# A change to a kernel

A Trainium2 kernel in Tile. Each change is traced through the code before it is run; then its result is given, and at the end why.

## The inputs

From the reference program:

~~~python
D_MODEL = 1024
BATCH = 1
SEQ = 256
DEPTH = 2
CTX_LEN = 256
GRID_W = 64
D_MIX = D_MODEL
EPS = 1e-6
F32 = jnp.float32
LRU_WIDTH = D_MIX // 4
LRU_HEADS = 4
LRU_HD = LRU_WIDTH // LRU_HEADS
CONV_W = 4
RG_C = 8.0
DA_WIDTH = D_MIX // 4
DA_HEADS = 4
DA_VD = DA_WIDTH // DA_HEADS
DA_QD = DA_VD // 2
ROPE_THETA = 10000.0
Q_BLOCK = 128
SG_WIDTH = D_MIX // 4
SG_HEADS = 4
SG_HD = SG_WIDTH // SG_HEADS
SG_CHUNK = 128
HG_WIDTH = D_MIX // 4
HG_HEADS = 4
HG_HD = HG_WIDTH // HG_HEADS
HG_CHUNK = 64
N_EXPERTS = 16
N_GROUPS = 4
EXP_PER_GROUP = N_EXPERTS // N_GROUPS
TOP_K = 2
D_EXPERT = 512
IN_COLS = 2 * LRU_WIDTH + 3 * DA_WIDTH + 2 * SG_WIDTH + 5 * HG_WIDTH
SPLITS = (2 * LRU_WIDTH, 2 * LRU_WIDTH + 3 * DA_WIDTH, 2 * LRU_WIDTH + 3 * DA_WIDTH + 2 * SG_WIDTH)
kernel_name = 'hybrid_parallel_heads_diffusion_block'
~~~

The reference program's inputs, by name, type and shape:

~~~text
x: float32 [1, 256, 1024]
c: float32 [1, 1024]
ctx: float32 [1, 256, 1024]
c_ctx: float32 [1024]
w_ada: float32 [2, 1024, 6144]
b_ada: float32 [2, 6144]
norm1_g: float32 [2, 1024]
norm2_g: float32 [2, 1024]
w_in: float32 [2, 1024, 3072]
w_out: float32 [2, 1024, 1024]
lru_conv_w: float32 [2, 4, 256]
lru_conv_b: float32 [2, 256]
lru_wr: float32 [2, 2, 4, 64, 64]
lru_br: float32 [2, 2, 256]
lru_wi: float32 [2, 2, 4, 64, 64]
lru_bi: float32 [2, 2, 256]
lru_lam: float32 [2, 2, 256]
da_lam: float32 [2, 4, 32]
da_subln_g: float32 [2, 64]
sg_norm_g: float32 [2, 256]
sg_w: float32 [2, 4, 128, 128]
sg_b: float32 [2, 4, 128]
hg_lb: float32 [2, 2, 256]
hg_norm_g: float32 [2, 256]
router_w: float32 [1024, 16]
router_b: float32 [16]
moe_w1: float32 [2, 16, 1024, 512]
moe_w3: float32 [2, 16, 1024, 512]
moe_w2: float32 [2, 16, 512, 1024]
final_norm_g: float32 [1024]
~~~

## The kernel

This version passes the check below. Parts that the changes do not touch are left out, as marked.

~~~python
import math
from itertools import chain
from contextlib import ExitStack, contextmanager
import numpy as np
import concourse.bass as bass
import concourse.tile as tile
from concourse import mybir
F32 = mybir.dt.float32
F32R = mybir.dt.float32r
BF16 = mybir.dt.bfloat16
I32 = mybir.dt.int32
U8 = mybir.dt.uint8
# ... lines 13 to 15 left out
P = 128
D = 1024
KB = D // P
L = 2
NE = 16
EPS = 1e-6
BIG = 8192.0
_M = dict(Q=2, vi=4)
BUFS = dict(
    M0=_M,
    M1=_M,
    R0=dict(raw2=5),
    R1=dict(raw2=7),
    E0=dict(gt=2, a2=2, sh=2, x=4, xs=1, w2=2, t=2),
    E1=dict(gt=1, a2=1, sh=1, x=2, xs=1, w2=1, t=2),
    X0=dict(xg=3, s1=2, y=2, raw3=2),
    X1=dict(xg=2, s1=2, raw3=2),
    C=dict(mk=1, x=4, xs=4, full=2),
)
NRAW = 3
USE = [(0, j) for j in range(4)] + [p for e in range(1, NE) for p in ((e, 0), (e - 1, 4), (e - 1, 5), (e, 1), (e, 2), (e, 3))]
USE += [(NE - 1, 4), (NE - 1, 5)]
RESERVE = (8, 8)
ADA_SLACK = (-1.0, 1.0)
PR = (60, 60)
LATE = 0
EARLY = 3
GH = (1, 3)
KORD = ((4, 5, 6, 7, 2, 3, 0, 1), (0, 1, 6, 7, 4, 5, 2, 3))
SLOTS = (32, 32)
NPRE = 3
NPP = 3
# ... lines 48 to 57 stand in the diff
NONE = 1 << 16
_C0 = dict(xa=0, ga=256, q=512, k=768, av=1024, u=1280, sv=1536, hq=1792, ffw=2048, fbw=2304, hi=2560, hg=2816)
def _win_groups(l):
    blk = {}
    for h in range(4):
        blk["hf", h] = [_C0[n] + 64 * h + j for n in ("ffw", "fbw") for j in range(64)]
    for n in ("hq", "k", "q", "xa", "ga", "u"):
        for b in range(2):
            blk[n, b] = [_C0[n] + 128 * b + j for j in range(128)]
    r = lambda n: list(range(_C0[n], _C0[n] + 256))
    out = []
    for g in ORDER[l]:
        if isinstance(g, str):
            out.append((g, r("hi") + r("av") if g == "iv" else r("hg") + r("sv")))
        else:
            out.append((g, blk[g[0]] + blk[g[1]]))
# ... lines 74 to 106 left out
def _cst_layout():
    o = 0
    for name, n in [("ident", 128), ("sel", 2), ("w4", 4), ("w16", 16), ("e16", 16), ("pt", 8),
# ... lines 110 to 115 left out
def _constants():
    c = np.zeros((P, NCST), np.float32)
    put = lambda n, a: c.__setitem__((slice(None), slice(CST[n][0], CST[n][0] + CST[n][1])), a)
    put("ident", np.eye(P))
# ... lines 120 to 139 left out
    for l in range(L):
        order = np.argsort([-n for n in SLOT[l][STAT:]], kind="stable")
        rk = np.full(16, -1)
        rk[STAT + order] = np.arange(NE - STAT)
        put(("rk", l), rk[None, :])
        put(("cap", l), np.array(SLOT[l])[None, :])
        put(("at", l), np.array(TILE[l][:NE])[None, :])
    pt = np.zeros((P, 4, 2))
    pt[:, :, 0] = np.arange(P)[:, None]
    pt[:, :, 1] = 128 * np.arange(4)[None, :] - BIG
    put("pt", pt.reshape(P, 8))
# ... lines 151 to 154 left out
    for lev in range(7):
        m = 1 << lev
        nb = 64 // m
        for w in range(2):
            tt = (np.arange(nb)[:, None] * 2 * m + (m if w == 0 else 0) + np.arange(m)[None, :]).reshape(-1)
# ... lines 160 to 165 left out
def pack(i):
# ... lines 167 to 171 left out
    w0 = i["w_ada"][:, :, :2048].reshape(L, KB, P, 2, KB, P)
    a["wad0"] = np.ascontiguousarray(w0.transpose(0, 4, 2, 1, 3, 5)).reshape(L, KB, P, 2048)
# ... lines 174 to 194 left out
    wm = np.zeros((L * NE, 6, P, 4, 512), f)
    for n, w in ((0, "moe_w1"), (2, "moe_w3")):
        wm[:, n:n + 2] = i[w].reshape(L * NE, 2, 4, P, 512).transpose(0, 1, 3, 2, 4)
    wm[:, 4:6] = i["moe_w2"].reshape(L * NE, 4, P, 2, 512).transpose(0, 3, 2, 1, 4)
    a["wmoe"] = wm.reshape(L * NE * 6, P, 2048)
# ... lines 200 to 266 left out
            c = max(n, 64) / 2400 * (out.ap[0][1] / 128 if kw.get("tile_position") else 1)
# ... lines 268 to 328 left out
class Kern:
    def __init__(self, tc, I, out, ctx):
        self.clk = Clocks()
        self.tc, self.nc, self.I, self.out = tc, Timed(tc.nc, self.clk), I, out
        self.count = {}
        pool = lambda n, b, **k: ctx.enter_context(tc.tile_pool(name=n, bufs=b, **k))
        self.cp = pool("const", 1)
# ... lines 336 to 361 left out
    def psmm(self):
        return self.psum(self.mmp, "mm", 2)
    def pstp(self):
        return self.psum(self.tpp, "tp", 2)
    def pssc(self):
        return self.psum(self.scp, "sc", 3)
    def pg(self, tag, *shape, dt=F32):
        return self.pgp.tile([P, *shape], dt, tag=tag, name=self.nm(tag), bufs=BUFS[self.scope][tag])
    def act(self, tag, dt):
        return self.ac.tile([P, 512], dt, tag=tag, name=self.nm(tag))
# ... lines 372 to 374 left out
    def scoped(self, name):
        with self.tc.tile_pool(name=self.nm(name), bufs=1, reuse_waits="tile") as p:
            self.pgp, self.scope = p, name
            yield p
    def s(self, shape, tag, dt=F32, bufs=None):
        return self.sp.tile(shape, dt, tag=tag, name=self.nm(tag), **({"bufs": bufs} if bufs else {}))
    def sx(self, shape, tag, dt=F32, bufs=1):
        return self.pgp.tile(shape, dt, tag=tag, name=self.nm(tag), bufs=bufs)
    def stream(self):
        it = []
        for l in range(L):
            ws = [("w", l, j) for j in range(12)]
            ad = [("a", l, cg, k) for cg in (1, 2) for k in range(KB)]
            late = []
            if l == 0:
                a0 = [("a", 0, 0, k) for k in range(KB)]
                it += ws[:2] + a0
                ad += [("a", 1, 0, k) for k in range(KB)]
                ad, late = ad[:len(ad) - LATE], ad[len(ad) - LATE:]
            else:
                it += ws[:2] + ad[:EARLY]
                ad = ad[EARLY:]
            ws = ws[2:]
            rate = len(ad) / len(ws)
            n = 0.0
            for w in ws:
                n += rate
                it.append(w)
                while n >= 1 and ad:
                    it.append(ad.pop(0))
# ... lines 405 to 410 left out
        self.pos = {k: n for n, k in enumerate(it)}
        self.ring = [n for n, k in enumerate(it) if k and (k[0] != "x" or k[2] >= BUFS[f"R{k[1]}"]["raw2"])]
        self.rank = {n: r for r, n in enumerate(self.ring)}
        self.cons, self.tiles, self.lp, self.gate_open = set(), {}, 0, 0
        self.aq = [k for k in it if k and k[0] == "a"]
    def wpos(self, l, e, j):
        return (l * NE + e) * 6 + j
    def nahead(self, l):
        return BUFS[f"R{l}"]["raw2"] + NRAW
    def pump(self):
        I = self.I
        while self.lp < len(self.items):
# ... lines 423 to 431 left out
            if k[0] == "x" and k[2] < BUFS[f"R{k[1]}"]["raw2"]:
                src = I["wmoe"][self.wpos(k[1], *USE[k[2]])]
                t = self.rp.tile([P, 2048], F32, tag="raw2", name=self.nm("raw"), bufs=BUFS[f"R{k[1]}"]["raw2"])
            else:
# ... lines 436 to 441 left out
                t = self.phys(self.rawp.tile([P, 2048], F32, tag="raw", name=self.nm("raw")), "raw", NRAW)
# ... lines 443 to 445 left out
            self.tiles[k] = t
# ... lines 447 to 452 left out
    def take(self, *k):
        assert k in self.tiles, k
        return self.tiles[k]
# ... lines 456 to 458 left out
    def load(self, src):
        if not self.pre:
            self.pre.append(self.fetch(src))
        return self.pre.pop(0)
    def fetch(self, src):
# ... lines 464 to 466 left out
        if r < n2:
            t = self.rp.tile([P, 2048], F32, tag="raw2", name=self.nm("raw"), bufs=n2)
        elif r < n2 + NRAW:
            t = self.rawp.tile([P, 2048], F32, tag="raw", name=self.nm("raw"))
        else:
            t = self.pg("raw3", 2048)
        i = self.nc.sync.dma_start(t, src)
        self.queue(i)
        if self.wait:
            self.tc.add_manual_dep(i.ins, self.wait.pop().ins.name, mybir.DependencyInfo(mybir.DependencyClass.Sync, mybir.DependencyReason.DATA),
                                   reason="first gather first")
        return t
    def split(self, ap, n=1024, after=None, eng=None):
# ... lines 480 to 482 left out
        if after is None:
            nc.scalar.copy(hi, ap)
        else:
            nc.scalar.activation(hi, ap, AF.Identity, bias=after)
        (eng or nc.vector).tensor_tensor(lo, ap, hi.bitcast(F32), op=ALU.subtract)
        return hi, lo
    def splitx(self, hi, lo, src, hi_eng="act"):
        nc = self.nc
        if hi_eng == "act":
            nc.scalar.copy(hi, src)
        else:
            nc.vector.tensor_copy(hi, src)
        nc.vector.tensor_tensor(lo, src, hi.bitcast(F32), op=ALU.subtract)
    def mm3(self, out, Lh, Ll, Rh, Rl, first, last):
# ... lines 497 to 499 left out
        self.last_mm = nc.tensor.matmul(out, lhsT=Ll, rhs=Rh, start=False, stop=last)
    def rsqrt(self, ms, n, tag):
# ... lines 502 to 509 left out
        for it in range(3):
            u = self.s([P, n], tag + "u")
            if n <= 2:
                for j in range(n):
                    c = slice(j, j + 1)
# ... lines 515 to 522 left out
    def rstd(self, ssq, n, dim, tag):
        ms = self.s([P, n], tag + "ms")
        self.nc.vector.tensor_scalar(ms, ssq, 1.0 / dim, EPS, op0=ALU.mult, op1=ALU.add)
        return self.rsqrt(ms, n, tag)
    def setup(self):
        nc, I, cp = self.nc, self.I, self.cp
        self.ncst = CST["rot"][0]
        self.cst = cp.tile([P, self.ncst], F32, name="cst")
        nc.sync.dma_start(self.cst[:, :130], I["cst"][:, :130])
        xt = {i: self.xload(i, I["tok"], nc.sync) for i in range(4)}
        self.pump()
        self.ident = self.C("ident")
        self.ones = cp.tile([P, P], F32, name="ones")
        nc.gpsimd.memset(self.ones, 1.0)
        self.ones_b = cp.tile([P, P], BF16, name="ones_b")
        nc.gpsimd.memset(self.ones_b, 1.0)
        self.bg = cp.tile([P, L, KB], F32, name="bg")
# ... lines 540 to 545 stand in the diff
        nc.scalar.activation(self.cT[:, :, 1], self.Pm("cc"), AF.Silu)
        lb = self.Pm("lb").rearrange("p (l h) -> p l h", l=L)
        self.lbv = cp.tile([P, 2, 4], F32, name="lbv")
        mxx = self.s([P, 4], "lbm")
        nc.vector.tensor_tensor(mxx, lb[:, 0], lb[:, 1], op=ALU.max)
        e = self.s([P, L, 4], "lbe")
        for l in range(L):
            nc.vector.tensor_tensor(e[:, l], lb[:, l], mxx, op=ALU.subtract)
        nc.scalar.activation(e, e, AF.Exp)
        sm = self.s([P, 4], "lbs")
        nc.vector.tensor_tensor(sm, e[:, 0], e[:, 1], op=ALU.add)
        rs = self.s([P, 4], "lbr")
        nc.vector.reciprocal(rs, sm)
        for l in range(L):
            nc.vector.tensor_tensor(e[:, l], e[:, l], rs, op=ALU.mult)
        nc.vector.tensor_tensor(sm, e[:, 0], e[:, 1], op=ALU.add)
        nc.vector.tensor_tensor(self.lbv[:, 0], sm, e[:, 0], op=ALU.subtract)
        nc.vector.tensor_scalar(self.lbv[:, 1], self.lbv[:, 0], -0.5, 0.5, op0=ALU.mult, op1=ALU.add)
        nc.vector.tensor_tensor(self.lbv[:, 0], self.lbv[:, 0], self.lbv[:, 1], op=ALU.add)
        self.sp4 = cp.tile([P, L, 4], F32, name="sp4")
        self.hb = cp.tile([P, L, 2, 4], F32, name="hb")
        self.lamv = cp.tile([P, L], F32, name="lamv")
        self.nsp4 = cp.tile([P, L, 4], F32, name="nsp4")
        for l in range(L):
# ... lines 570 to 593 left out
            for j, n in enumerate(("br", "bi")):
# ... lines 595 to 597 left out
        self.ybd = [self.dr.tile([512 - 256 * l, D], F32, name=f"ybd{l}") for l in range(L)]
        self.x1d = self.dr.tile([256, D], F32, name="x1d")
        self.sld = [self.dr.tile([P * (TILE[l][NE] + NXMAX), 2], I32, name=f"sld{l}") for l in range(L)]
        return xt
    def loads2(self):
        nc, I, cp = self.nc, self.I, self.cp
        mk = self.pg("mk", 1152)
        nc.sync.dma_start(mk, I["mk"])
        self.mk = cp.tile([P, 7, 2, 64], U8, name="mk")
        nc.gpsimd.tensor_copy(self.mk.rearrange("p a b c -> p (a b c)"), mk[:, 0:896])
        self.ub = cp.tile([P, P], BF16, name="ub")
        nc.gpsimd.tensor_copy(self.ub, mk[:, 896:1024])
        self.iota_b = cp.tile([P, P], BF16, name="iota_b")
        nc.gpsimd.tensor_copy(self.iota_b, mk[:, 1024:1152])
        nc.sync.dma_start(self.cst[:, 130:], I["cst"][:, 130:self.ncst])
        self.rb = cp.tile([P, 16], F32, name="rb")
# ... lines 614 to 616 left out
        self.rw = cp.tile([P, KB, 16], F32, name="rw")
# ... lines 618 to 620 left out
    def setup2(self):
        nc = self.nc
        none = self.sx([P, TILE[0][NE] + NXMAX, 2], "none", I32)
        nc.gpsimd.memset(none, NONE)
        for l in range(L):
            nc.gpsimd.dma_start(self.slv(l), none[:, :TILE[l][NE] + NXMAX])
        for l in range(L):
# ... lines 628 to 632 left out
            nc.vector.reduce_sum(sr, pr, axis=AX.X)
            nc.scalar.activation(sr, sr, AF.Exp)
            dd = self.s([P, 1], "dld")
            nc.vector.tensor_tensor(dd, sr[:, 0:1], sr[:, 1:2], op=ALU.subtract)
# ... lines 637 to 656 left out
    def rowsrc(self, name, n):
        r = self.I["row"]
        return bass.AP(tensor=r.tensor, offset=r.offset + ROW[name][0], ap=[[0, P], [1, n]])
    def ada_next(self):
# ... lines 661 to 664 left out
        _, l, cg, k = self.aq.pop(0)
        w = self.take("a", l, cg, k)
        if cg == 0:
            ps = self.adp.tile([P, 512], F32, tag="ad", name=self.nm("ad"))
            for kk in range(KB):
                j = kk % 4
                nc.tensor.matmul(ps[32 * j:32 * j + 32, 0:256], lhsT=self.cT[:, kk, :], rhs=w[:, kk * 256:kk * 256 + 256],
                                 start=(kk < 4), stop=(kk >= 4), skip_group_check=True, tile_position=(0, 32 * j))
            self.used("a", l, cg, k)
            bt = self.ac.tile([P, 512], F32, tag="md", name=self.nm("md"), bufs=1)
# ... lines 675 to 677 left out
        if k == 0:
            bt = self.adbt = self.ac.tile([P, 512], F32, tag="md", name=self.nm("md"), bufs=1)
# ... lines 680 to 688 left out
        ps = self.adps
        for j in range(4):
            nc.tensor.matmul(ps[32 * j:32 * j + 32, :], lhsT=self.cT[:, k, :], rhs=w[:, j * 512:(j + 1) * 512],
                             start=(k == 0), stop=(k == KB - 1), skip_group_check=True, tile_position=(0, 32 * j))
        self.used("a", l, cg, k)
        if k == KB - 1:
# ... lines 695 to 697 left out
        (l, k, ps, bt), self.adcol = self.adcol, None
# ... lines 699 to 708 left out
    def ada_end(self, l, cg, ps):
        nc, I = self.nc, self.I
        bt = self.adbt
        nc.vector.tensor_tensor(bt, ps, bt, op=ALU.add)
# ... lines 713 to 716 left out
        pt = self.pstp()
# ... lines 718 to 737 left out
    def ln1(self, l, xt):
# ... lines 739 to 772 left out
        for _ in range(l * EARLY):
            self.ada_next()
        for k in range(KB):
            pt = self.pstp()
# ... lines 777 to 787 left out
            for c in range(2):
                sl = slice(256, 512) if c == 0 else slice(0, 256)
                nc.scalar.activation(full[:, sl], pt[:, sl], AF.Identity, bias=self.mc[l, 0][:, k, c:c + 1],
                                     scale=self.mc[l, 1][:, k, c:c + 1])
# ... lines 792 to 796 left out
    def mix(self, l):
        self.l, self.ot = l, ((0, 1, 2, 3) if l == 0 else (2, 3))
        self.no, self.o0 = len(self.ot), self.ot[0] * P
        self.slot = {}
        self.own = [self.newslot(f"slot{j}") for j in range(SLOTS[l])]
        self.yt = [self.ac.tile([P, D], F32, tag="yf", name=self.nm("yf"), bufs=KB // 2) for _ in range(KB // 2)]
# ... lines 803 to 806 left out
        self.yf, self.have, self.v = {}, set(), {}
# ... lines 808 to 811 left out
        gens = [self.hg(h) for h in range(4)] + [self.stk(n, b) for b in range(2) for n in "kq"]
# ... lines 813 to 868 left out
        t = self.pgp.tile([P, 512], F32, tag=tag, name=self.nm("slot"))
        self.slot[t.name] = tag
# ... lines 871 to 882 left out
    def gemm(self):
        nc, I, l = self.nc, self.I, self.l
        groups, j = [], 0
        for g, _ in _win_groups(l):
# ... lines 887 to 902 left out
        def ada(last=False):
# ... lines 904 to 910 left out
        for g, js in groups:
# ... lines 912 to 942 left out
            else:
                name = g
                on = getattr(self, "on_" + name)
                tiles = (0, 1, 2, 3) if name == "iv" else self.ot
                for t in range(0, len(tiles), 2):
                    pair = tiles[t:t + 2]
                    ps = [self.psmm() for _ in pair]
                    last = t + 2 == len(tiles)
# ... lines 951 to 978 left out
    def parts(self, srcs):
        out = []
        for src in srcs:
            raw = self.take(*src)
# ... lines 983 to 990 left out
        nc.scalar.activation(f, ps, AF.Tanh, scale=0.5)
# ... lines 992 to 1004 left out
    def hg(self, h):
# ... lines 1006 to 1014 left out
        nc.scalar.activation(K, f, AF.Copy, scale=-1.0, bias=1.0)
# ... lines 1016 to 1018 left out
        ps = self.pssc()
# ... lines 1020 to 1028 left out
        for lev in range(7):
            m = 1 << lev
            nb, nblk, b0 = 64 // m, 256 // m, o0 // (2 * m)
# ... lines 1032 to 1062 left out
        pt = self.pstp()
# ... lines 1064 to 1077 left out
        for rows, order in ((slice(0, 64), (0, 1, 2, 3)), (slice(64, 128), (1, 0, 3, 2))):
# ... lines 1079 to 1102 left out
        return bass.AP(tensor=a.tensor, offset=a.offset, ap=[list(a.ap[0]), [b.offset - a.offset, 2]] + [list(x) for x in a.ap[1:]])
# ... lines 1104 to 1106 left out
    def gate(self):
# ... lines 1108 to 1132 left out
    def hgout(self, hp):
# ... lines 1134 to 1153 left out
        pt = self.pstp()
# ... lines 1155 to 1159 left out
    def on_k(self, b, ps, name="k"):
# ... lines 1161 to 1194 left out
    def att(self, b, hh):
# ... lines 1196 to 1203 left out
        for a, i in enumerate(self.ot):
# ... lines 1205 to 1231 left out
            pt = self.pstp()
# ... lines 1233 to 1249 left out
    def attn(self, b):
# ... lines 1251 to 1265 left out
        pt = self.pstp()
# ... lines 1267 to 1277 left out
    def lru(self, b):
# ... lines 1279 to 1321 left out
        for d in range(2):
# ... lines 1323 to 1325 left out
            for sl in (slice(0, 256), slice(256, 512)):
                nc.vector.tensor_tensor_scan(rev(h[:, sl]), rev(a[d][:, sl]), rev(iu[:, sl]), init, op0=ALU.mult, op1=ALU.add)
                last = sl.stop - 1 if d == 0 else sl.start
# ... lines 1329 to 1339 left out
    def sg(self, b):
# ... lines 1341 to 1347 left out
        for a in range(no):
            for hh in range(2):
                h = 2 * b + hh
                nc.tensor.matmul(pv[hh * 64:hh * 64 + 64, a * P:(a + 1) * P], lhsT=self.v["gz", ot[a]][:, 256 + h * 64:256 + h * 64 + 64],
                                 rhs=w[:, h * P:(h + 1) * P], start=True, stop=True, skip_group_check=True,
                                 tile_position=(0, hh * 64))
# ... lines 1354 to 1359 left out
    def wout(self, l, xsrc):
        nc, I = self.nc, self.I
# ... lines 1362 to 1369 left out
        yh, yl = {}, {}
# ... lines 1371 to 1402 left out
        def half(i, a, n):
# ... lines 1404 to 1406 left out
            pt = self.pstp()
# ... lines 1408 to 1416 left out
        def logits(i, a, n, t):
            for k in range(4):
                nc.tensor.matmul(pl[:, a * 16:a * 16 + 16], lhsT=t[:, k * P:(k + 1) * P], rhs=w2[1 if i < 2 else 0][:, 4 * n + k, :],
                                 start=(a == 0 and n == 0 and k == 0), stop=(a == len(ot) - 1 and n == 1 and k == 3),
                                 skip_group_check=True)
# ... lines 1422 to 1427 left out
        def norm(i, a):
            c = 1 if i < 2 else 0
            h = xt[i]
            last = i == ot[-1]
# ... lines 1432 to 1495 left out
    def route(self, l, NT):
# ... lines 1497 to 1509 left out
        nc.vector.reduce_max(gs, pairs, axis=AX.X)
# ... lines 1511 to 1516 left out
        nc.vector.reduce_max(gm, g4(gs), axis=AX.X)
# ... lines 1518 to 1521 left out
        nc.vector.reduce_max(km, g4(og), axis=AX.X)
# ... lines 1523 to 1546 left out
        for oh, t in ((oh1, t1), (oh2, t2)):
            tt(x, sc, oh, op=ALU.mult)
            nc.vector.reduce_sum(t, v4(x), axis=AX.X)
        tt(den, t1, t2, op=ALU.add)
        nc.vector.reciprocal(den, den)
        rec = self.rt["rec"]
        for k, t in enumerate((t1, t2)):
# ... lines 1554 to 1558 left out
        nd = NE - STAT
# ... lines 1560 to 1562 left out
        sel = self.rt["sel"] = f([P, nd, nd], "sel", BF16)
# ... lines 1564 to 1567 left out
        nc.vector.reduce_sum(rk, big, axis=AX.X)
        tt(sel, along(rk), down(self.C(("rk", l))[:, STAT:]), op=ALU.is_equal)
        nc.vector.memset(cap[:, 0:STAT], float(SLOT[l][0]))
        tt(big, sel.rearrange("p s e -> p e s"), along(self.C(("cap", l))[:, STAT:]), op=ALU.mult)
        nc.vector.reduce_sum(cap[:, STAT:], big, axis=AX.X)
        d, ext = f([P, 16], "key"), f([P, 16], "ext")
        tt(d, cnt, cap, op=ALU.subtract)
        nc.vector.tensor_scalar(ext, d, 0.0, None, op0=ALU.is_gt)
        for c in range(1, -(-(NT * P - min(SLOT[l])) // P)):
# ... lines 1577 to 1579 left out
        tt(exc, inc, ext, op=ALU.subtract)
        self.rt.update(inc=inc, exc=exc, cap=cap)
        nx = f([P, 1], "nx", I32)
        nc.vector.tensor_copy(nx, inc[:, 15:16])
        self.rt["nx"] = nx
        yield
        tt(big, sel, along(self.C("e16")[:, STAT:]), op=ALU.mult)
        idx = self.rt["idx"] = self.sx([P, nd], "wix", I32)
        nc.vector.reduce_sum(rk, big, axis=AX.X)
        nc.vector.tensor_copy(idx, rk)
        TT = TILE[l][NE] + NXMAX
        at = f([P, 16], "at")
        nc.vector.tensor_copy(at[:, 0:STAT], self.C(("at", l))[:, 0:STAT])
        tt(big, sel.rearrange("p s e -> p e s"), along(self.C(("at", l))[:, STAT:]), op=ALU.mult)
        nc.vector.reduce_sum(at[:, STAT:], big, axis=AX.X)
        more = f([P, 16], "key")
        nc.vector.scalar_tensor_tensor(more, exc, float(TILE[l][NE]), at, op0=ALU.add, op1=ALU.subtract)
        over, u = f([P, NT, 16], "ov"), f([P, NT, 16], "u")
        byt = lambda t: t[:, None, :].to_broadcast([P, NT, 16])
        XT = f([P, 2, 2, NT], "XT")
        tt(over, v4(pos), byt(cap), op=ALU.is_gt)
        for j, (step, base) in enumerate(((cap, None), (more, at))):
            tt(u, over, byt(step), op=ALU.mult)
            if j == 0:
                tt(u, v4(pos), u, op=ALU.subtract)
            else:
                tt(u, u, byt(base), op=ALU.add)
            w = over if j else f([P, NT, 16], "w")
            for k, oh in enumerate((oh1, oh2)):
                tt(w, u, v4(oh), op=ALU.mult)
                nc.vector.reduce_sum(XT[:, j, k], w, axis=AX.X)
        q, r = f([P, 2, NT], "q"), f([P, 2, NT], "r")
        nc.vector.tensor_scalar(q, XT[:, 0], 128.0, None, op0=ALU.is_gt)
        for c in range(2, NT):
# ... lines 1614 to 1616 left out
        ri = f([P, 2, NT], "ri", I32)
        nc.vector.tensor_scalar(ri, r, -float(TT), None, op0=ALU.add)
        puts = []
        for a in range(NT):
            for k in range(2):
                i = nc.gpsimd.indirect_dma_start(out=self.sld[l][:, :], in_=rec[:, a, k, :], in_offset=None,
                                                 out_offset=bass.IndirectOffsetOnAxis(ap=ri[:, k, a:a + 1], axis=0),
                                                 bounds_check=P * TT - 1, oob_is_err=False)
                for j in puts:
                    self.tc.declare_no_dep(i.ins, j.ins, reason="rows of other slots")
                puts.append(i)
        tab = self.rt["tab"] = f([P, TILE[l][NE], 2], "tab", I32)
        nc.gpsimd.dma_start(tab, self.slv(l)[:, 0:TILE[l][NE]])
# ... lines 1630 to 1634 left out
    def rowconst(self, l):
        nc = self.nc
        NT = len(self.otiles(l))
        f = lambda shape, tag, dt: self.rp.tile(shape, dt, tag="r" + tag, name=self.nm(tag), bufs=1)
        R, rec = f([P, NT, 2], "R", BF16), f([P, NT, 2, 2], "rec", I32)
        self.rt = dict(NT=NT, R=R, rec=rec)
        nc.gpsimd.tensor_copy(R, self.C("pt").rearrange("p (a e) -> p a e", e=2)[:, :NT])
        nc.gpsimd.tensor_copy(rec[:, :, :, 0], self.C("tok")[:, :NT, None].to_broadcast([P, NT, 2]))
    def first_slots(self, l):
        nc, rt = self.nc, self.rt
        NT = rt["NT"]
        nd = NE - STAT
        for tag, n, dt in (("src", STAT, I32), ("cnt", 16, F32), ("key", 16, F32), ("cap", 16, F32), ("big", nd * nd, F32), ("rke", 16, F32),
                           ("sel", nd * nd, BF16), ("ext", 16, F32), ("inc", 16, F32), ("exc", 16, F32), ("nx", 1, I32),
                           ("at", 16, F32), ("ov", 16 * NT, F32), ("u", 16 * NT, F32), ("w", 16 * NT, F32)):
            self.sx([P, n], "r" + tag, dt)
        src = self.sx([P, STAT], "rsrc", I32)
        ps = self.pstp()
        for e in range(STAT):
            for a in range(NT):
                c = a * 16 + e
                oh = self.sx([P, P], "oh", BF16, bufs=NT)
                nc.vector.tensor_scalar(oh, self.iota_b, rt["pos"][:, c:c + 1], None, op0=ALU.is_equal)
                for j in range(2):
                    nc.tensor.matmul(ps[:, e:e + 1], lhsT=oh, rhs=rt["R"][:, a, j:j + 1], start=(a + j == 0), stop=(a == NT - 1 and j == 1))
        i = nc.vector.tensor_scalar(src, ps[:, 0:STAT], BIG, None, op0=ALU.add)
        self.xgs = [self.pg("xg", D) for j in range(BUFS[self.scope]["xg"])]
        if l == 0:
            for _ in range(BUFS[self.scope]["y"]):
                self.pg("y", D)
        nc.gpsimd.memset(self.xgs[0], 0.0)
        xg = [self.gather(l, src[:, 0:1], m=SLOT[l][0])]
        with self.tc.issue_after(self.wait[0].ins):
            for t in self.xgs[1:]:
                nc.gpsimd.memset(t, 0.0)
                if len(xg) < STAT:
                    xg.append(self.gather(l, src[:, len(xg):len(xg) + 1], 1, m=SLOT[l][0]))
        self.zero0 = self.sx([P, 1], "z0")
        nc.vector.tensor_scalar(self.zero0, ps[:, 0:1], 0.0, None, op0=ALU.mult)
        return xg, i
    def extra_slots(self, l, i):
        nc, rt = self.nc, self.rt
# ... lines 1677 to 1679 left out
        j, se, sei = rt["j"], f([P, 1], "se"), f([P, 1], "sei", I32)
        nc.vector.tensor_scalar(sel, rt["exc"], j, None, op0=ALU.is_le)
        nc.vector.tensor_scalar(t, rt["inc"], j, None, op0=ALU.is_gt)
        tt(sel, sel, t, op=ALU.mult)
        tt(t, sel, self.C("e16"), op=ALU.mult)
        nc.vector.reduce_sum(se, t, axis=AX.X)
        nc.vector.tensor_copy(sei, se)
        nc.vector.tensor_scalar(j, j, 1.0, None, op0=ALU.add)
        S = f([P, 1, 2], "S", I32)
        nc.gpsimd.dma_start(S, self.slv(l)[:, TILE[l][NE]:][:, bass.ds(i, 1)])
        return (sei, *self.slot_of(S[:, 0]))
    def moe(self, l, route):
        nc, tc = self.nc, self.tc
        self.yi, self.gi, self.wi = 0, 0, len(self.pre)
        xg, sl = {}, {}
        both = lambda e: [e] + ["x"] * (l == 0 and e == TWO)
        gens, srcs = {}, {}
        def source(e):
            if e not in srcs:
                srcs[e] = (self.wdyn(l, self.rt["idx"][0:1, e - STAT:e - STAT + 1]) if e >= STAT
# ... lines 1700 to 1707 stand in the diff
        with tc.issue_after(i.ins):
            for _ in range(3):
                next(route)
        for e in range(NE):
            for n, t in zip(both(e), range(TILE[l][e], TILE[l][e + 1])):
                sl[n] = self.slot_of(self.rt["tab"][:, t])
        begin(0)
        next(gens[0])
        for e in range(NE):
            if e == STAT:
                while len(self.pre) < AHEAD2[l]:
                    m, j = USE[self.wi]
                    self.pre.append(self.fetch(source(m)(j)))
                self.extras(l)
            if STAT <= e + 2 < NE:
                for n in both(e + 2):
                    xg[n] = self.gather(l, *sl[n], m=min(P, SLOT[l][e + 2]))
            for j in range(2):
                if e or j:
                    next(gens[e])
                if e:
                    next(gens[e - 1], None)
            next(gens[e])
            if e == NE - 1:
                while self.wi < len(USE):
                    self.pre.append(self.fetch(source(USE[self.wi][0])(USE[self.wi][1])))
                self.combine_g2(l)
            if e + 1 < NE:
                begin(e + 1)
            next(gens[e])
        for _ in gens[NE - 1]:
            pass
        with tc.issue_after(self.last_y.ins):
# ... lines 1741 to 1743 left out
        with tc.issue_after(self.last_y.ins), tc.issue_after(self.last_mm.ins):
            self.combine(l)
    def yring(self):
        if self.l == 0:
            return self.pg("y", D)
        self.yi += 1
        return self.yt[2 + self.yi % 2]
    def ring_tile(self, dt=F32):
        l = self.l
        return self.rp.tile([P, 2, D], dt, tag="raw2", name=self.nm("raw"), bufs=BUFS[f"R{l}"]["raw2"])
    def combine_g2(self, l):
        t = self.ring_tile()
        self.g2r = {}
        for c in ((1, 0) if l == 0 else (0,)):
            self.g2r[c] = t[:, c]
            self.nc.sync.dma_start(t[:, c], self.modd[l][c:c + 1, 5 * D:6 * D].to_broadcast([P, D]))
        if l == 1:
            fg = self.I["fg"]
            self.fgr = t[:, 1]
            self.nc.sync.dma_start(self.fgr, bass.AP(tensor=fg.tensor, offset=fg.offset, ap=[[0, P], [1, D]]))
    def combine_rows(self, l):
# ... lines 1765 to 1767 left out
        for a in range(0, len(ot), 2):
            t = self.ring_tile()
            for j in range(2):
                self.yr[ot[a + j]] = t[:, j]
                nc.sync.dma_start(t[:, j], self.ybd[l][(a + j) * P:(a + j + 1) * P])
        if l == 1:
            for i in ot:
                y = self.yr[i]
                nc.gpsimd.tensor_tensor(y, y, self.g2r[0], op=ALU.mult)
    def wdyn(self, l, i):
        ev = self.nc.values_load(i, min_val=0, max_val=NE - 1, engines=[mybir.EngineType.SP])
        wm = self.I["wmoe"][l * NE * 6:(l + 1) * NE * 6].rearrange("(e c) p n -> e c p n", c=6)
        return lambda c: wm[bass.ds(ev, 1), c].rearrange("o p n -> (o p) n")
    def extras(self, l):
        nc, tc = self.nc, self.tc
        j = self.rt["j"] = self.sx([P, 1], "xj")
        nc.vector.memset(j, 0.0)
        nx = nc.values_load(self.rt["nx"][0:1, 0:1], min_val=0, max_val=NXMAX)
        with tc.For_i(0, nx, 1) as i:
            sei, *sl = self.extra_slots(l, i)
            y = self.xgs[self.gi % len(self.xgs)]
            xg = self.gather(l, *sl, to=y)
            for _ in self.expert(l, self.wdyn(l, sei[0:1, 0:1]), [(xg, *sl)], P, alone=y):
                pass
    def gather(self, l, src, *sl, to=None, m=P):
        nc = self.nc
        xg = to
        if xg is None:
            xg = self.xgs[self.gi % len(self.xgs)]
            self.gi += 1
        i = nc.gpsimd.indirect_dma_start(out=xg[:m, :], out_offset=None, in_=self.h2d[l][:, :],
                                     in_offset=bass.IndirectOffsetOnAxis(ap=src[:m], axis=0),
                                     bounds_check=self.rt["NT"] * P - 1, oob_is_err=False)
        if not sl:
            self.wait = [i]
        return xg
    def halves_of(self, wsrc, alone, n):
        nc = self.nc
        for j in range(6):
            if not alone:
                raw = self.load(wsrc(j))
            for hf in range(2):
                c = slice(hf * 1024, (hf + 1) * 1024)
                if alone:
                    src, hl = alone
                    nc.sync.dma_start(src, wsrc(j)[:, c])
                    for q in (slice(0, 512), slice(512, 1024)):
                        self.splitx(*hl, src[:, q])
                        yield hl
                else:
# ... lines 1818 to 1824 stand in the diff
            yo, alone = alone, (self.yring(), self.hilo())
        ws = self.halves_of(wsrc, alone, ahead)
        ws = chain([next(ws) for _ in range(2 * ahead)], ws)
        x = []
        for xg, *_ in tiles:
            for b in range(2):
                pt = self.pstp()
                for k in range(4):
                    nc.tensor.transpose(pt[:, k * m:(k + 1) * m], xg[:m, (4 * b + k) * P:(4 * b + k + 1) * P], self.ident[:m, :m])
                hi, lo = self.hilo()
                self.splitx(hi[:, :4 * m], lo[:, :4 * m], pt[:, :4 * m])
                x.append((hi, lo))
        yield
        ph = []
        for w in range(2):
            pw = [self.pssc() if w + i < 2 else self.psmm() for i in range(len(tiles))]
            ph.append(pw)
            for c in range(2):
                for hf in range(2):
                    for kk in range(2):
                        k = c * 4 + hf * 2 + kk
                        t = slice((k % 4) * m, (k % 4) * m + m)
                        hi, lo = next(ws)
                        for i, ps in enumerate(pw):
                            xh, xl = x[2 * i + c]
                            self.mm3(ps[:m], xh[:, t], xl[:, t], hi, lo, k == 0, k == KB - 1)
                    if (w, c, hf) in ((0, 0, 0), (0, 0, 1), (1, 0, 1)):
                        yield
        ss = []
        for p1 in ph[0]:
            s1 = self.pg("s1", 512)
            nc.scalar.activation(s1[:m], p1[:m], AF.Silu)
            ss.append(s1)
        yield
        es = []
        for s1, p3, (_, rows, _) in zip(ss, ph[1], tiles):
            nc.vector.tensor_tensor(s1[:m], s1[:m], p3[:m], op=ALU.mult)
            pt = self.pstp()
            for k in range(4):
                nc.tensor.transpose(pt[:, k * m:(k + 1) * m], s1[:m, k * P:(k + 1) * P], self.ident[:m, :m])
# ... lines 1865 to 1881 stand in the diff
                t = slice(k * m, k * m + m)
                hi, lo = next(ws)
                for i, ps in enumerate(py):
# ... lines 1885 to 1905 stand in the diff
        ot = self.otiles(l)
        col = lambda h: slice(h * 512, h * 512 + 512)
        def rows(a, h, ps):
            nc.tensor.matmul(ps, lhsT=self.ident, rhs=self.yr[ot[a]][:, col(h)], start=True, stop=False)
            return ps
        def last(a, h, ps):
            nc.tensor.matmul(ps, lhsT=self.ohT[:, a], rhs=yh[:, col(h)], start=False, stop=False)
            nc.tensor.matmul(ps, lhsT=self.ohT[:, a], rhs=yl[:, col(h)], start=False, stop=True)
            return self.x2[ot[a]][h]
        if l == 1:
            for a in range(2):
                ps = [rows(a, h, self.psmm() if a + h == 2 else self.pssc()) for h in range(2)]
                for h in range(2):
                    x = last(a, h, ps[h])
                    nc.vector.tensor_tensor(x, x, ps[h], op=ALU.add)
            return
        for u, (a, h) in enumerate((a, h) for a in range(len(ot)) for h in range(2)):
            i = ot[a]
            ps = rows(a, h, self.psmm() if u % 2 == 0 else self.pssc())
            x = last(a, h, ps)
            t = self.pg("s1", 512)
            nc.vector.tensor_tensor(t, ps, self.g2r[1 if i < 2 else 0][:, col(h)], op=ALU.mult)
# ... lines 1928 to 1930 left out
    def final(self, xt):
# ... lines 1932 to 1934 left out
        for a in range(2):
            for n in range(2):
                scr = self.pg("xs", D)
# ... lines 1938 to 1943 left out
        for a in range(2):
            for n in range(2):
                x, c = xt[2 + a][n], slice(n * 512, n * 512 + 512)
                if n == 0:
                    nc.scalar.activation(x, x, AF.Copy, scale=r[:, a:a + 1])
# ... lines 1949 to 1951 left out
    def run(self):
        self.stream()
        self.rp, self.flight = None, []
        with self.scoped("C"):
            self.prm = self.cp.tile([P, NPRM], F32, name="prm")
# ... lines 1957 to 1961 left out
        for l in range(L):
# ... lines 1963 to 1965 left out
            with self.scoped(f"R{l}") as self.rp:
                self.pump()
                with self.scoped(f"E{l}"):
# ... lines 1969 to 1971 left out
                    next(route)
# ... lines 1973 to 1986 left out
def kernel(**inputs):
# ... lines 1988 to 1990 left out
    arrays, I = {}, {}
    for name, a in pack(inputs).items():
        arrays[f"in_{name}_dram"] = a
        I[name] = nc.dram_tensor(f"in_{name}_dram", a.shape, mybir.dt.from_np(a.dtype), kind="ExternalInput").ap()
# ... lines 1995 to 1999 left out
~~~

## The check

Each version is built for the chip and then run in the instruction-level simulator with its race detector on. The run must end, and the outputs must be finite and agree with the reference within bounds. A version can fail by a data race, a semaphore race, a deadlock, NaN or inf, wrong values, a read of memory that it has not written, or a refusal by the build. The simulator fills memory that was never written with NaN and refuses most reads of bytes that still belong to an earlier tile. Tile gives a tile its slot at its first write; tiles of one tag take their slots in the order in which the code first writes them, while other ready work may be reordered; a deadlock over slots is found when the kernel is built.

## Change 1, to the kernel above

~~~diff
--- before.py
+++ after.py
@@ -48,10 +48,11 @@
 AHEAD2 = (9, 11)
 FLIGHT = 3
 STAT = 2
-TWO = 8
+TWO = 4
+HALF = 64
 SLOT = (
-    (128, 128, 128, 128, 112, 96, 96, 96, 256, 80, 80, 80, 64, 64, 64, 64),
-    (96, 96, 128, 112, 80, 64, 64, 48, 48, 48, 48, 32, 32, 32, 32, 32),
+    (128, 128, 128, 64, 256, 64, 128, 64, 112, 64, 96, 64, 96, 64, 80, 64),
+    (64, 64, 64, 64, 128, 64, 64, 64, 96, 64, 64, 64, 64, 64, 64, 64),
 )
 TILE = [np.cumsum([0] + [-(-n // P) for n in SLOT[l]]).tolist() for l in range(L)]
 NXMAX = 16
@@ -540,6 +541,8 @@
         for l in range(L):
             nc.vector.scalar_tensor_tensor(self.bg[:, l], self.Pm(("b1", l)), 1.0, self.Pm(("g1", l)), op0=ALU.add, op1=ALU.mult)
         self.adcol = None
+        self.fold = cp.tile([P, HALF], F32, name="fold")
+        nc.vector.tensor_tensor(self.fold, self.ident[:, 0:HALF], self.ident[:, HALF:P], op=ALU.add)
         self.cT = cp.tile([P, KB, 32], F32, name="cT")
         nc.gpsimd.memset(self.cT, 0.0)
         nc.scalar.activation(self.cT[:, :, 0], self.Pm("c"), AF.Silu)
@@ -1700,8 +1703,10 @@
                            else lambda c: self.I["wmoe"][self.wpos(l, e, c)])
             return srcs[e]
         def begin(e):
-            gens[e] = self.expert(l, source(e), [(xg.pop(n), *sl[n]) for n in both(e)], min(P, SLOT[l][e]), last=e == NE - 1,
-                                  ahead=NPRE * (e == 0))
+            if self.whole(l, e):
+                gens[e] = self.expert32(l, source(e), (xg.pop(e), *sl[e]), SLOT[l][e], last=e == NE - 1)
+            else:
+                gens[e] = self.expert(l, source(e), [(xg.pop(n), *sl[n]) for n in both(e)], min(P, SLOT[l][e]), ahead=NPRE * (e == 0))
             next(gens[e])
         first, i = self.first_slots(l)
         xg.update(enumerate(first))
@@ -1818,7 +1823,7 @@
                     hi, lo = self.split(raw[:, c], after=self.zero0 if NPP <= 2 * j + hf < n else None, eng=nc.gpsimd if 2 * j + hf < min(n, NPP) else None)
                     yield hi[:, 0:512], lo[:, 0:512]
                     yield hi[:, 512:1024], lo[:, 512:1024]
-    def expert(self, l, wsrc, tiles, m, last=False, ahead=0, alone=False):
+    def expert(self, l, wsrc, tiles, m, ahead=0, alone=False):
         nc, tc = self.nc, self.tc
         NT = self.rt["NT"]
         if alone is not False:
@@ -1865,17 +1870,8 @@
             eh, el = self.hilo()
             self.splitx(eh[:, :4 * m], el[:, :4 * m], pt[:, :4 * m])
             es.append((eh, el))
-            if last:
-                self.ohT = self.act("ah", F32R).rearrange("p (a t) -> p a t", t=P)[:m]
-                rel = self.s([P, 4], "rel", bufs=1)
-                for a in range(NT):
-                    nc.vector.tensor_scalar(rel[:m, a:a + 1], rows[:m], 1.0 - 128.0 * a, None, op0=ALU.add)
-                    nc.vector.tensor_scalar(self.ohT[:, a], self.iota_b[:m], rel[:m, a:a + 1], None, op0=ALU.is_equal)
-                t = self.ring_tile(F32R)
-                yh, yl = self.ylast = t[:m, 0], t[:m, 1]
-        yield
-        if not last:
-            ys = [yo if alone else self.yring() for _ in tiles]
+        yield
+        ys = [yo if alone else self.yring() for _ in tiles]
         for n in range(2):
             py = [self.psmm() for _ in tiles]
             for k in range(4):
@@ -1885,21 +1881,103 @@
                     self.mm3(ps[:m], es[i][0][:, t], es[i][1][:, t], hi, lo, k == 0, k == 3)
             c = slice(n * 512, n * 512 + 512)
             for i, ps in enumerate(py):
-                g = tiles[i][2][:m]
-                if last and l == 1:
-                    yf = self.pg("s1", 512)[:m]
-                    nc.vector.scalar_tensor_tensor(yf, ps[:m], g, self.g2r[0][:m, c], op0=ALU.mult, op1=ALU.mult)
-                    nc.scalar.copy(yh[:, c], yf)
-                    self.last_y = nc.vector.tensor_tensor(yl[:, c], yf, yh.bitcast(F32)[:, c], op=ALU.subtract)
-                elif last:
-                    nc.scalar.activation(yh[:, c], ps[:m], AF.Copy, scale=g)
-                    self.last_y = nc.vector.scalar_tensor_tensor(yl[:, c], ps[:m], g, yh.bitcast(F32)[:, c], op0=ALU.mult, op1=ALU.subtract)
-                else:
-                    nc.scalar.activation(ys[i][:m, c], ps[:m], AF.Copy, scale=g)
-        for y, (_, rows, *_) in zip(() if last else ys, tiles):
-            nc.gpsimd.indirect_dma_start(out=self.ybd[l][:, :], out_offset=bass.IndirectOffsetOnAxis(ap=rows[:m], axis=0),
-                                         in_=y[:m, :], in_offset=None, bounds_check=NT * P - 1, oob_is_err=False,
-                                         compute_op=ALU.add)
+                nc.scalar.activation(ys[i][:m, c], ps[:m], AF.Copy, scale=tiles[i][2][:m])
+        for y, (_, rows, *_) in zip(ys, tiles):
+            self.add_rows(l, y, rows, m)
+    def add_rows(self, l, y, rows, m):
+        self.nc.gpsimd.indirect_dma_start(out=self.ybd[l][:, :], out_offset=bass.IndirectOffsetOnAxis(ap=rows[:m], axis=0),
+                                          in_=y[:m, :], in_offset=None, bounds_check=self.rt["NT"] * P - 1, oob_is_err=False,
+                                          compute_op=ALU.add)
+    def whole(self, l, e):
+        return l == 1 or SLOT[l][e] <= HALF
+    def expert32(self, l, wsrc, tile, m, last=False):
+        nc = self.nc
+        xg, rows, gate = tile
+        g, NT = gate[:m], self.rt["NT"]
+        G = 2 if m == HALF else 1
+        def weights():
+            for j in range(6):
+                raw = self.load(wsrc(j))
+                for k in range(4):
+                    yield raw[:, k * 512:(k + 1) * 512]
+        ws = weights()
+        def mm(ps, lhsT, k, n):
+            a = k % G
+            kw = dict(tile_position=(0, a * m)) if G > 1 else {}
+            self.last_mm = nc.tensor.matmul(ps[a * m:a * m + m], lhsT=lhsT, rhs=next(ws), start=k < G, stop=k >= n - G,
+                                            skip_group_check=True, **kw)
+        x = []
+        nb = 512 // m if G > 1 else 4
+        for b in range(KB // nb):
+            pt = self.pstp()
+            for k in range(nb):
+                nc.tensor.transpose(pt[:, k * m:(k + 1) * m], xg[:m, (nb * b + k) * P:(nb * b + k + 1) * P], self.ident[:m, :m])
+            t = self.act("ah", F32)
+            nc.scalar.copy(t[:, :nb * m], pt[:, :nb * m])
+            x += [t[:, k * m:(k + 1) * m] for k in range(nb)]
+        yield
+        p1, p3 = self.pssc(), self.pssc()
+        for w, ps in enumerate((p1, p3)):
+            for k in range(KB):
+                mm(ps, x[k], k, KB)
+                if (w, k) in ((0, 1), (0, 3), (1, 3)):
+                    yield
+        s1, s3 = self.pg("s1", 512), None
+        if G > 1:
+            s3 = self.pg("s1", 512)
+            nc.scalar.copy(s1, p1)
+            nc.vector.tensor_copy(s3, p3)
+        else:
+            nc.scalar.activation(s1[:m], p1[:m], AF.Silu)
+        yield
+        h = self.act("ah", F32)
+        pt = self.pstp()
+        if G > 1:
+            for j, s in enumerate((s1, s3)):
+                for k in range(4):
+                    o = (4 * j + k) * m
+                    nc.tensor.matmul(pt[:, o:o + m], lhsT=s[:, k * P:(k + 1) * P], rhs=self.fold, start=True, stop=True)
+            t = self.act("al", F32)
+            nc.scalar.activation(t[:, :4 * m], pt[:, :4 * m], AF.Silu)
+            nc.vector.tensor_tensor(h[:, :4 * m], t[:, :4 * m], pt[:, 4 * m:8 * m], op=ALU.mult)
+        else:
+            nc.vector.tensor_tensor(s1[:m], s1[:m], p3[:m], op=ALU.mult)
+            for k in range(4):
+                nc.tensor.transpose(pt[:, k * m:(k + 1) * m], s1[:m, k * P:(k + 1) * P], self.ident[:m, :m])
+            nc.scalar.copy(h[:, :4 * m], pt[:, :4 * m])
+        if last:
+            self.ohT = self.act("ah", F32R).rearrange("p (a t) -> p a t", t=P)[:m]
+            rel = self.s([P, 4], "rel", bufs=1)
+            for a in range(NT):
+                nc.vector.tensor_scalar(rel[:m, a:a + 1], rows[:m], 1.0 - 128.0 * a, None, op0=ALU.add)
+                nc.vector.tensor_scalar(self.ohT[:, a], self.iota_b[:m], rel[:m, a:a + 1], None, op0=ALU.is_equal)
+            t = self.ring_tile(F32R)
+            yh, yl = self.ylast = t[:m, 0], t[:m, 1]
+        yield
+        y = None if last else self.yring()
+        for n in range(2):
+            py = self.psmm()
+            for k in range(4):
+                mm(py, h[:, k * m:(k + 1) * m], k, 4)
+            c = slice(n * 512, n * 512 + 512)
+            ps = py[:m]
+            if G > 1:
+                t = self.pg("s1", 512)[:m]
+                nc.scalar.copy(t, py[m:2 * m])
+                nc.vector.tensor_tensor(t, t, ps, op=ALU.add)
+                ps = t
+            if last and l == 1:
+                yf = self.pg("s1", 512)[:m]
+                nc.vector.scalar_tensor_tensor(yf, ps, g, self.g2r[0][:m, c], op0=ALU.mult, op1=ALU.mult)
+                nc.scalar.copy(yh[:, c], yf)
+                self.last_y = nc.vector.tensor_tensor(yl[:, c], yf, yh.bitcast(F32)[:, c], op=ALU.subtract)
+            elif last:
+                nc.scalar.activation(yh[:, c], ps, AF.Copy, scale=g)
+                self.last_y = nc.vector.scalar_tensor_tensor(yl[:, c], ps, g, yh.bitcast(F32)[:, c], op0=ALU.mult, op1=ALU.subtract)
+            else:
+                nc.scalar.activation(y[:m, c], ps, AF.Copy, scale=g)
+        if not last:
+            self.add_rows(l, y, rows, m)
     def combine(self, l):
         nc = self.nc
         yh, yl = self.ylast
~~~

### Trace

1. Hunks in order.
 - Constants: `TWO` goes from 8 to 4, `HALF = 64` is new, and both `SLOT` rows are reordered and resized. `TILE` and the `rk`, `cap`, `at` constants follow from them.
 - `setup`: adds `self.fold`, [128, 64] F32 in the const pool, 256 bytes a partition, from two halves of `self.ident`.
 - `begin`: picks `expert32` when `self.whole(l, e)`, else `expert`.
 - `expert`: loses `last`. Its scatter moves into `add_rows`.
 - `expert32`: new. Uses tags `ah`, `al`, `s1`, PSUM tags `tp`, `sc`, `mm`, ring tag `raw2`, and two column tiles of the array when m = 64.

2. Slots. Layer 0 has one 256 at index 4, so `TILE[0]` runs 0,1,2,3,4,6,...,17. `both(4)` is `[4, "x"]` and the range is 4..5, so the zip pairs two with two. Layer 1 has no entry above 128, so `TILE[1][16]` is 16. `cap[:, 0:STAT]` is set from `SLOT[l][0]`: 128,128 in layer 0 and 64,64 in layer 1, equal for both static experts. `rk` comes from a stable argsort, so an unsorted row is acceptable. Closed.

3. Gather ring. With `xg=3` in layer 0, `gi` 0 and 1 are the static gathers, expert 2 takes `xgs[2]`, 3 takes `xgs[0]`, 4 takes `xgs[1]`, "x" takes `xgs[2]`, 5 takes `xgs[0]`. Is "x" issued while expert 2 still needs `xgs[2]`? `begin(2)` ran at the end of e = 1 and its `next` emitted the transposes; the "x" gather is at e = 2. Tile orders write after read. Rows beyond m are never read, since `xg[:m, ...]` is used. Closed.

4. `fold`. It reads `self.ident`, whose 128 columns arrive with `self.cst[:, :130]` before it. It is 1 at p = c and p = c + 64. Both inputs start at partition 0. A [128,128] s1 block as lhsT against fold gives the transposed sum of the two partition halves, [128, 64]. Closed.

5. Column tiles. For m = 64, `a = k % 2`, output `ps[0:64]` or `ps[64:128]`, `tile_position=(0, 0)` or `(0, 64)`, `start=k < 2`, `stop=k >= n - 2`. Does the second start wipe the first chain? The Trainium skill's PSUM page says the bits are cleared per bank and per 32-partition quadrant written, and the two tiles use different quadrants. Both chains have the same row tile. N is 512 fp32, one bank. Closed.

6. Operands. Weights are F32 raw tiles, lhsT is F32 from tag `ah`, so the types agree. `h` multiplies an SBUF `t` by PSUM `pt[:, 256:512]`: one PSUM input. `nc.scalar.copy(t, py[m:2 * m])` reads PSUM at start partition 64 and writes SBUF at 0, and `tensor_tensor(t, t, ps)` has one SBUF and one PSUM input. No refusal follows from a quoted rule; the skill does not state one on differing input and output starts.

7. Weight order. `load` pops `self.pre[0]`, so consumption has to follow `USE`. `expert32` yields after x, after (0,1), (0,3), (1,3), after s1, and before y: six, the same as `expert`. Loop e = 1 consumes (1,0), then (0,4), (0,5) in the tail of gens[0], then (1,1), (1,2), (1,3). That matches `USE`. `wmoe` chunk layout gives k = 4c + quarter for w1 and w3, and (n, k) for w2. Closed.

8. Slots of tag `s1`. Previously a one-tile expert held one `s1` tile over the yield that follows Silu. `expert32` with G = 2 holds two: `s1, s3 = self.pg("s1", 512), None` and `s3 = self.pg("s1", 512)`, written by `nc.scalar.copy(s1, p1)` and `nc.vector.tensor_copy(s3, p3)`. Their last readers are the fold matmuls after the `yield`. `BUFS` gives `s1=2` in X0 and X1. The question is what else first-writes `s1` between that yield and the folds.

9. Normal neighbours. After the yield of expert e, the driver runs expert e+1 up to (0,1), then resumes e through its folds. Expert e+1 does not write `s1` there. Later `t` tiles (and `yf` in the last expert) come after the folds: t0, then t1, each freed by its scale. In the last expert of layer 1, t0 and yf0 hold two, t1 takes t0's slot after the multiply that reads it. No cycle in that stream.

10. The exception is e == STAT = 2, where the loop body starts with `self.extras(l)` before any `next`. State of gens[1] there: `begin(1)` at the end of e = 0 reaches yield 1; in e = 1, j = 0 reaches (0,1), j = 1 reaches (0,3), `next(gens[e])` reaches (1,3), then `begin(2)`, then the closing `next(gens[e])` runs the rest of w3, writes s1 and s3, and stops at `yield`. The folds of gens[1] are emitted only at e = 2, j = 0, by `next(gens[e - 1], None)`, after `extras`.

11. What `extras` needs: inside `with tc.For_i(0, nx, 1) as i:` it drives `self.expert(..., P, alone=y)`, which runs `s1 = self.pg("s1", 512)` and writes it with `activation(s1[:m], p1[:m], AF.Silu)`. It needs one `s1` slot.

12. Layer 0: `SLOT[0][1]` is 128, so `whole(0, 1)` is False and gens[1] is an `expert` holding one `s1`. One held plus one in the loop is 2 of 2. It fits, as in the passing version. Expert 0 has finished by then.

13. Layer 1: `whole(1, 1)` is True and `SLOT[1][1]` is 64, so G = 2 and gens[1] holds both s1 and s3. The loop's `s1` would be the third live tile of a two-slot tag. Could either held tile be released first? All four matmuls reading s1 and all four reading s3 stand after the loop. Could they be moved ahead of it? The folds are the first writes of a `tp` tile, and the transposes in the loop first write `tp` tiles ahead of it; tiles of one tag go in the order in which the code first writes them, so the folds stay behind the loop. The folds first write a `tp` tile, which in the order of the code follows the loop's own `tp` tiles, so the release of the held pair comes after the loop, and the loop never gets its `s1` slot.

14. Could the loop draw on another pool? `pg` takes `self.pgp` with `BUFS[self.scope][tag]`; `s1` is listed only under X0 and X1, and `xg`, used by the same phase, likewise, so the tag is shared and has two slots in layer 1. A run-time `nx` of zero does not help, because slots are assigned when the kernel is built.

15. Remaining places, briefly. PSUM `sc`: p1 and p3 of gens[1] are read by the copies before the loop, so `sc` is free for it. `ah` demand of `expert32` at m = 64 is one x tile where the old code had two; its pool depth is left out. `ohT`, `ylast` and the ring tile keep their place for the last expert, with m = 64 in both layers.

16. Weighing. Numerics, PSUM flags and weight order close. The `s1` tag in layer 1 does not: two live tiles across the extras loop, a third wanted inside it, two slots. It holds on every schedule and is met while the kernel is built. The forecast is a slot deadlock.

Verdict before the run: it deadlocks (chance of passing: 4 in 100).

### Result

The version deadlocked.

~~~text
DeadlockException: Deadlock detected!
Tile s1_2030_9403 (needed by I-9255, BassTileLoopBlock from kernel.py::1791) is waiting for a slot of tag 's1' of pool 'X1_1929' (bufs=2); all of that tag's slots are held by s1_2001_9203, s1_2002_9204.
If the tiles on a line above must be live at the same time, raise bufs= for their tag or give some of them another tag.
  line 2074, in kernel: with tile.TileContext(nc) as tc:
~~~

## Trying a fix

Step 13 found it: the holders s1_2001_9203 and s1_2002_9204 are gens[1]'s `s1` and `s3` in layer 1; s1_2030_9403 is the `extras` loop's tile, with bufs=2. One of the held pair must leave the tag; `al` likely has room and costs no space.

~~~diff
--- before.py
+++ after.py
@@ -1925,5 +1925,5 @@
         s1, s3 = self.pg("s1", 512), None
         if G > 1:
-            s3 = self.pg("s1", 512)
+            s3 = self.act("al", F32)
             nc.scalar.copy(s1, p1)
             nc.vector.tensor_copy(s3, p3)
~~~

One held `s1` plus the loop's one makes two of two. The risk moves to `al`. If `hilo` draws there, as is likely, the passing version held two pairs for expert 2 and the loop uses four, so six slots exist; layer 1 now needs five. In layer 0, expert 4's four and one `s3` make five, and the folds free `s3` before `t`. A fault hidden behind the deadlock, in values or tiling, remains possible. Chance of passing: 80 in 100.

The patched version passed the check.

The run confirms that `s3` in `al` clears the slot deadlock; how much depth `al` has to spare stays a guess at left-out lines, and the patched version was not run on a chip. The patch cures the fault for the check and keeps the whole change. "must leave the tag" is too strong: the message also offers "raise bufs= for their tag". What it gives up is one `al` slot while `s3` waits for its folds. The code shows no second place to mend.

## Why change 1 failed

The rule that decides the case comes from the slot allocator: tiles of one tag that have to be live together need as many slots, and a loop block cannot wait on a release whose readers are themselves held behind the block, as the folds are here by the order of first writes in tag `tp`. Before the change, expert 1 was built by `expert` in both layers and kept a single `s1` over the pause, which left the second slot to the loop in `extras`.

On a chip. The build stops while the instructions are being ordered, so no program exists and nothing reaches a chip.

The trace in hindsight. Steps 10, 11 and 13 decided it, and they hold. Recounting bears the numbers out: six yields in each generator, expert 1 parked at its fifth, `s1=2` in X1, one tile held in layer 0, `TILE[0]` ending at 17.

The result settles the doubt of step 14 about the pool, and it shows that the loop asks for its slot as one block. The patched version, which keeps the column tiles, `fold` and the copy from partition 64, ran through the simulator without complaint. Step 15 left the depth of `ac`'s tags open; the run shows only that it suffices for this patch.

To carry over. When a generator that yields between a tile's write and its last read starts holding more tiles of a tag, list what the driver emits during that pause, a runtime loop such as `extras` included, and count live tiles against `bufs` in each layer.
